# A change to a kernel

A Trainium2 kernel in Tile. Each change is traced through the code before it is run; then its result is given, and at the end why.

## The inputs

From the reference program:

~~~python
D_MODEL = 1024
BATCH = 1
SEQ = 256
DEPTH = 2
BLOCK = 128
EPS = 1e-6
ML_HEADS = 4
ML_HEAD_DIM = 128
ML_WIDTH = ML_HEADS * ML_HEAD_DIM
ML_CONV = 4
SG_GROUPS = 4
SG_GROUP_DIM = 128
SG_WIDTH = SG_GROUPS * SG_GROUP_DIM
FOX_HEADS = 4
FOX_HEAD_DIM = 128
FOX_WIDTH = FOX_HEADS * FOX_HEAD_DIM
DIFF_HEADS = 4
DIFF_QK_DIM = 64
DIFF_V_DIM = 128
DIFF_WIDTH = DIFF_HEADS * DIFF_V_DIM
ROPE_THETA = 500000.0
ROPE_DIMS = DIFF_QK_DIM // 4
D_FF = 2816
N_EXPERTS = 8
TOP_K = 2
D_FF_EXPERT = 3584
EVEN_SPLITS = (ML_WIDTH, ML_WIDTH, ML_WIDTH, ML_WIDTH, 2 * ML_HEADS, SG_WIDTH, SG_WIDTH)
ODD_SPLITS = (FOX_WIDTH, FOX_WIDTH, FOX_WIDTH, FOX_HEADS,
              DIFF_HEADS * 2 * DIFF_QK_DIM, DIFF_HEADS * 2 * DIFF_QK_DIM, DIFF_WIDTH)
EVEN_PROJ = sum(EVEN_SPLITS)
ODD_PROJ = sum(ODD_SPLITS)
kernel_name = "hybrid_mlstm_gmlp_fox_diff_moe"
~~~

The reference program's inputs, by name, type and shape:

~~~text
x: float32 [1, 256, 1024]
even_norm_mix: float32 [1, 1024]
even_w_in: float32 [1, 1024, 3080]
even_ml_conv_w: float32 [1, 4, 1024]
even_ml_conv_b: float32 [1, 1024]
even_ml_gate_b: float32 [1, 2, 4]
even_ml_norm_g: float32 [1, 512]
even_sg_norm_g: float32 [1, 512]
even_sg_w: float32 [1, 4, 128, 128]
even_sg_b: float32 [1, 4, 128]
even_w_out: float32 [1, 1024, 1024]
even_norm_ffn: float32 [1, 1024]
ffn_w_gate_up: float32 [1, 1024, 5632]
ffn_w_down: float32 [1, 2816, 1024]
odd_norm_mix: float32 [1, 1024]
odd_w_in: float32 [1, 1024, 3076]
odd_fox_f_b: float32 [1, 4]
odd_diff_lambda: float32 [1, 4, 64]
odd_diff_norm_g: float32 [1, 128]
odd_w_out: float32 [1, 1024, 1024]
odd_norm_ffn: float32 [1, 1024]
moe_w_router: float32 [1, 1024, 8]
moe_w_gate_up: float32 [1, 8, 1024, 7168]
moe_w_down: float32 [1, 8, 3584, 1024]
final_norm: float32 [1024]
~~~

## The kernel

This version passes the check below. Parts that the changes do not touch are left out, as marked.

~~~python
import math
from contextlib import ExitStack, contextmanager
import numpy as np
import concourse.bass as bass
import concourse.tile as tile
from concourse import mybir
from concourse._compat import with_exitstack
F32 = mybir.dt.float32
F32R = mybir.dt.float32r
BF16 = mybir.dt.bfloat16
I32 = mybir.dt.int32
AF = mybir.ActivationFunctionType
OP = mybir.AluOpType
AX = mybir.AxisListType
PSUM = bass.MemoryType.PSUM
D = 1024
S = 256
H = 4
EPS = 1e-6
DFF = 2816
NE = 8
# ... lines 22 to 32 stand in the diff
C_CONVW = 32
C_CONVB = 64
C_SGB = 72
C_MLG = 76
C_DNG = 80
C_GI = 81
C_GF = 82
C_FF = 83
C_COS = 84
C_SIN = 100
N_CONST = 116
@with_exitstack
def body(ctx: ExitStack, tc: tile.TileContext, x_in, cst_in, lam_in, sgg_in, sgw_in, eg_in, fg_in, wr_in, fin_in,
         ew_s, ew_t, ew_o, ff_gu, ff_d, ow_s, ow_t, ow_o, moe_gu, moe_d, out):
    nc = tc.nc
    PE, ACT, DVE, POOL, SP = nc.tensor, nc.scalar, nc.vector, nc.gpsimd, nc.sync
    const = ctx.enter_context(tc.tile_pool(name="const", bufs=1))
    main = ctx.enter_context(tc.tile_pool(name="main", bufs=1))
    hl_p = ctx.enter_context(tc.tile_pool(name="hl", bufs=HL_BUFS))
    raw_p = ctx.enter_context(tc.tile_pool(name="raw", bufs=1))
    pre_stack = ctx.enter_context(ExitStack())
    pre = pre_stack.enter_context(tc.tile_pool(name="pre", bufs=1, side="right"))
    ring = [(raw_p, f"raw{i}") for i in range(RAW_BUFS)]
    spare = [ring.pop() for _ in range(SPARE)]
    def more_slots(n):
        p = ctx.enter_context(tc.tile_pool(name=f"raw_{len(ring)}", bufs=1, reuse_waits="tile"))
        ring.extend((p, f"raw{len(ring)}") for _ in range(n))
    def take(shape, dt, keep=False):
        p, name = slot = ring.pop(0)
        if not keep:
            ring.append(slot)
        r = p.tile(shape, dt, name=name)
        return (r, slot) if keep else r
    def load(*srcs):
        r, slot = take([128, 1024], F32, keep=True)
        n = 1024 // len(srcs)
        for i, src in enumerate(srcs):
            SP.dma_start(r[:, i * n:(i + 1) * n], src)
        return r, slot
    def split(half, cuts=1):
        r, slot = half
        hi = hl_p.tile([128, 1024], F32R, name="whi")
        p, name = spare[0]
        lo = p.tile([128, 1024], F32R, name=name)
        ring.append(spare.pop(0))
        spare.append(slot)
        n = 1024 // cuts
        for i in range(0, 1024, n):
# ... lines 81 to 98 stand in the diff
                hi, lo, done = split(raw, cuts)
            n = 2048 // k
            for i in range(k // 2):
                tiles.append((hi[:, i * n:(i + 1) * n], lo[:, i * n:(i + 1) * n]))
        if log is not None:
            log.append(done)
        return tiles
    def mm3(o, a, b, first, last):
# ... lines 107 to 112 stand in the diff
        return pair[0][:, k, sl], pair[1][:, k, sl]
    TS = (slice(0, 128), slice(128, 256))
    NS = (slice(0, 512), slice(512, 1024))
    cst = const.tile([128, N_CONST], F32, name="cst")
    ACT.dma_start(cst, cst_in)
    x_sb, x_slots = zip(*(take([128, D], F32, keep=True) for _ in range(2)))
    w0 = []
    for n in range(2):
        for t in range(2):
            SP.dma_start(x_sb[t][:, NS[n]], x_in[:, t, NS[n]])
        w0.append(load(ew_s[0][n]))
# ... lines 124 to 126 left out
    POOL.memset(ident, 0.0)
    POOL.affine_select(ident, ident, pattern=[[-1, 128]], base=0, channel_multiplier=1,
                       compare_op=OP.not_equal, fill=1.0)
    ones = const.tile([128, 128], F32, name="ones")
    DVE.memset(ones, 1.0)
    mhalf = const.tile([128, 8], F32, name="mhalf")
    ACT.activation(mhalf, ones[:, :8], AF.Copy, scale=-0.5)
# ... lines 134 to 136 left out
    POOL.affine_select(sel, ones[:4, None, :128].to_broadcast([4, 4, 128]), pattern=[[-1, 4], [0, 128]], base=0,
                       channel_multiplier=1, compare_op=OP.is_equal, fill=0.0)
    def junk(n, pool=pre):
        return pool.tile([128, 512], BF16, name="junk")[:, :n]
    def rms_scale(pool, ss, n, name, w, gain=1.0):
        ms = pool.tile([128, w], F32, name=name + "_ms")
        DVE.tensor_scalar(ms, ss, 1.0 / n, EPS, op0=OP.mult, op1=OP.add)
        r = pool.tile([128, w], F32, name=name + "_r")
        POOL.tensor_tensor(r, ms, mhalf[:, :w], op=OP.pow)
        if gain != 1.0:
            r2 = pool.tile([128, w], F32, name=name + "_r2")
            DVE.tensor_scalar(r2, r, gain, None, op0=OP.mult)
            return r2
        return r
    def scale_split(p, g, dst, k0, t):
        f = pre.tile([128, 4, 128], F32, name="ssplit", bufs=2)
        scaled = DVE.tensor_mul(f, p, g[:, :, None].to_broadcast([128, 4, 128]))
        hi, lo = (d[:, k0:k0 + 4, TS[t]] for d in dst)
        return scaled, ACT.activation(hi, f, AF.Copy), DVE.tensor_sub(lo, f, hi.bitcast(F32))
    @contextmanager
    def behind(*instructions):
        with ExitStack() as st:
            for i in instructions:
                st.enter_context(tc.issue_after(i.ins))
            yield
    class Norm:
        def __init__(self, psum, idx):
            self.psum, self.idx, self.n = psum, idx, 0
            self.hT = (main.tile([128, 8, 256], F32R, name="hTh"), main.tile([128, 8, 256], F32R, name="hTl"))
            self.ss = pre.tile([128, 2, 2], F32, name="nss", bufs=2)
        def half(self, t, n, added=None, mm=None):
# ... lines 168 to 170 left out
        def turn(self, t, n):
            xs = x_sb[t][:, NS[n]]
            p = self.psum.tile([128, 4, 128], F32, name="wk")
            for k in range(4):
                transpose(p[:, k], xs[:, k * 128:(k + 1) * 128])
            c0 = C_NORM + 8 * self.idx + 4 * n
            self.last = scale_split(p, cst[:, c0:c0 + 4], self.hT, 4 * n, t)
            if (t, n) != (1, 0):
                self.square(t, n)
# ... lines 180 to 198 left out
    def split_T(psum, y, dst, k0, t, scale=None):
        p = psum.tile([128, 4, 128], F32, name="wk")
# ... lines 201 to 208 left out
    def proj_tok(hT, src0, src1, psum, t_outer=False):
        acc = [psum.tile([128, 512], F32, name="acc") for _ in range(2)]
        w = []
        for kg, src in enumerate((src0, src1)):
# ... lines 213 to 222 left out
    def proj_chan(hT, src, psum, tag="acc", mid=None, **kw):
        acc = [psum.tile([128, 256], F32, name=tag) for _ in range(2)]
# ... lines 225 to 232 left out
    def gate_weights(pool, raw, width, groups):
        hi, lo = (pool.tile([128, 8, width], F32R, name=n) for n in ("gwh", "gwl"))
# ... lines 235 to 240 left out
    def gate_proj(gw, hT, psum, mid=None):
        g = psum.tile([gw[0].shape[2], 256], F32, name="wk")
# ... lines 243 to 250 left out
        ACT.activation(az, az, AF.Exp, scale=-1.0)
        ACT.activation(az, az, AF.Ln, bias=1.0)
        lf = pool.tile([n, 256], F32, name="lsf")
        DVE.tensor_scalar(lf, z, bias, 0.0, op0=OP.add, op1=OP.min)
        DVE.tensor_sub(lf, lf, az)
        return lf
    def x_add(acc, t, n):
        xs = x_sb[t][:, NS[n]]
        return DVE.tensor_add(xs, acc, xs)
    def out_proj(yT, src, psum, done):
        acc = [[psum.tile([128, 512], F32, name="acc") for _ in range(2)] for _ in range(2)]
# ... lines 262 to 268 left out
        for t in range(2):
            for n in range(2):
                for k in range(4, 8):
                    mm = mm3(acc[t][n], cols(yT, k, TS[t]), (w[k][0][:, NS[n]], w[k][1][:, NS[n]]), False, k == 7)
                with behind(*wait):
                    added = x_add(acc[t][n], t, n)
                wait = done(t, n, added, mm) or ()
    def even_mixer(psum, pool, nm):
        hT = nm.hT
        qk = []
        for i in range(4):
            if i == 0:
                acc = proj_chan(hT, None, psum, after=nm.lasts, loaded=w0, cuts=2)
                nm.bcast()
            else:
                with behind(*nm.last):
                    acc = proj_chan(hT, ew_s[i], psum)
# ... lines 286 to 327 left out
        ACT.activation(fl_r, fl_r, AF.Exp, scale=-1.0)
        va = [pool.tile([128, 4, 129], F32, name=f"va{t}") for t in range(2)]
        acc = proj_tok(hT, ew_t[0], ew_t[1], psum)
        for t in range(2):
            DVE.memset(va[t][:, :, 128:129], 1.0)
            ACT.activation(va[t][:, :, 0:128], acc[t].rearrange("p (h d) -> p h d", h=4), AF.Copy,
                           scale=nm.r[:, t:t + 1])
        cp = psum.tile([128, 2, 3, 4], F32, name="wk")
# ... lines 336 to 345 left out
            mp = psum.tile([128, 4, 128], F32, name="wk")
# ... lines 347 to 354 left out
        kp = psum.tile([128, 4, 128], F32, name="wk")
# ... lines 356 to 361 left out
            c_ps = psum.tile([128, 2, 129], F32, name="wk")
# ... lines 363 to 368 left out
            sp = psum.tile([128, 4, 128], F32, name="wk")
# ... lines 370 to 375 left out
                n_ps = psum.tile([128, 2, 129], F32, name="wk")
# ... lines 377 to 382 left out
                    i_ps = psum.tile([128, 2, 129], F32, name="wk")
# ... lines 384 to 404 left out
        POOL.affine_select(sgm, sgm, pattern=[[0, 4], [1, 128]], base=0, channel_multiplier=-1,
                           compare_op=OP.is_ge, fill=0.0)
        sgg = pool.tile([128, 512], F32, name="sgg")
        SP.dma_start(sgg, sgg_in.to_broadcast([128, 512]))
        acc = proj_tok(hT, ew_t[2], ew_t[3], psum)
# ... lines 410 to 418 left out
            mp = psum.tile([128, 4, 128], F32, name="wk")
# ... lines 420 to 425 left out
        yT = (main.tile([128, 8, 256], F32R, name="yTh"), main.tile([128, 8, 256], F32R, name="yTl"))
        acc = proj_tok(hT, ew_t[4], ew_t[5], psum)
# ... lines 428 to 436 left out
        acc = proj_tok(hT, ew_t[6], ew_t[7], psum, t_outer=True)
# ... lines 438 to 444 left out
    def ffn(psum, pool, nm, done):
        hT = nm.hT
        acc = None
        NP = DFF // 256
        acts = {}
        def up(p):
            a = (pool.tile([128, 2, 256], F32R, name="ah", bufs=3), pool.tile([128, 2, 256], F32R, name="al", bufs=3))
            gu = []
# ... lines 453 to 456 left out
            for i in range(2):
                g, u = gu.pop(0) if gu else proj_chan(hT, ff_gu[2 * p + i], psum, "wk")
                gs = pool.tile([128, 256], F32, name="gs", bufs=2)
# ... lines 460 to 462 left out
                at = pool.tile([128, 256], F32, name="at", bufs=2)
# ... lines 464 to 468 left out
        def down(p):
            w = split_block(ff_d[p], 2)
            a = acts.pop(p)
            for k in range(2):
                for t in range(2):
                    for n in range(2):
                        mm3(acc[t][n], cols(a, k, TS[t]), (w[k][0][:, NS[n]], w[k][1][:, NS[n]]),
                            p == 0 and k == 0, False)
# ... lines 477 to 487 left out
        for p in range(NP):
            up(p)
            if p == 1:
                acc = [[psum.tile([128, 512], F32, name="acc") for _ in range(2)] for _ in range(2)]
# ... lines 492 to 494 left out
    def odd_mixer(psum, nm, release):
        hT = nm.hT
        stack = [ExitStack() for _ in range(3)]
        late, mid, pool = (st.enter_context(tc.tile_pool(name=n, bufs=1, side="right"))
# ... lines 499 to 504 left out
        after = [(nm.last[1], nm.added)]
# ... lines 506 to 508 left out
        for i in range(4):
            with behind(*(nm.last if i else ())):
                acc = proj_chan(hT, ow_s[i], psum, after=None if i else after)
# ... lines 512 to 548 left out
        def softmax_rows(lp, nk, n):
            lg = mid.tile([128, n, 256], F32, name="lg", bufs=3)
            mx = mid.tile([128, n], F32, name="mx", bufs=2)
            nm_ = mid.tile([128, n], F32, name="nm", bufs=2)
            sm = mid.tile([128, n], F32, name="sm", bufs=3)
# ... lines 554 to 563 left out
            p = psum.tile([128, 2, 128], F32, name="wk")
# ... lines 565 to 570 left out
        for t in range(2):
            nk = 128 * (t + 1)
            for hh in range(2):
                lp = psum.tile([128, 2, 256], F32, name="wk")
# ... lines 575 to 585 left out
        for i in range(2):
            acc = proj_tok(hT, ow_t[2 * i], ow_t[2 * i + 1], psum)
            d = mid.tile([128, 4, 256], F32, name=f"dT{i}")
            for t in range(2):
# ... lines 590 to 593 left out
                pr = mid.tile([128, 4, 8, 8], F32, name="pr", bufs=2)
# ... lines 595 to 600 left out
                p = psum.tile([128, 4, 128], F32, name="wk")
# ... lines 602 to 606 left out
        for t in range(2):
            nk = 128 * (t + 1)
            for hh in range(2):
                sm = []
                for j in range(2):
                    js = slice(64 * j, 64 * j + 64)
                    lp = psum.tile([128, 2, 256], F32, name="wk")
                    for i in range(2):
                        h = 2 * hh + i
                        PE.matmul(lp[:, i, :nk], dT[0][js, h, TS[t]], dT[1][js, h, :nk], start=True, stop=True)
                    sm.append(softmax_rows(lp, nk, 2))
                (pe0, rs0), (pe1, rs1) = sm
                r1 = mid.tile([128, 2], F32, name="r1", bufs=2)
                DVE.tensor_scalar(r1, rs1, nlam, None, op0=OP.mult)
                for i in range(2):
                    pd = pe0[:, i, :nk]
                    DVE.tensor_scalar(pd, pd, rs0[:, i:i + 1], None, op0=OP.mult)
                    DVE.scalar_tensor_tensor(pd, pe1[:, i, :nk], r1[:, i:i + 1], pd, op0=OP.mult, op1=OP.add)
# ... lines 625 to 627 left out
        yT = (main.tile([128, 8, 256], F32R, name="yTh"), main.tile([128, 8, 256], F32R, name="yTl"))
        def values(i, name, t_outer):
            acc = proj_tok(hT, ow_t[2 * i], ow_t[2 * i + 1], psum, t_outer)
            v = []
            for t in range(2):
                vt = late.tile([128, 4, 128], F32, name="val", bufs=3)
                ACT.activation(vt, acc[t].rearrange("p (h d) -> p h d", h=4), AF.Copy, scale=nm.r[:, t:t + 1])
                v.append(vt)
            return v
        def pv(P, v, t):
            o = psum.tile([128, 4, 128], F32, name="wk")
            for h in range(4):
                for b in range(t + 1):
                    PE.matmul(o[:, h], P[t, h][:, b], v[b][:, h], start=b == 0, stop=b == t)
            return o
        v = values(2, "fv", False)
        for t in range(2):
            o = pv(foxP, v, t)
            y = late.tile([128, 512], F32, name="t512", bufs=3)
            for hh in range(2):
                DVE.tensor_mul(y[:, hh * 256:(hh + 1) * 256].rearrange("p (h d) -> p h d", h=2), o[:, 2 * hh:2 * hh + 2],
                               foxR[t, hh][:, :, None].to_broadcast([128, 2, 128]))
            split_T(psum, y, yT, 0, t)
        v = values(3, "dv", True)
        for t in range(2):
            o = pv(dP, v, t)
            ss = late.tile([128, 4], F32, name="dss", bufs=2)
            for h in range(4):
                ACT.activation(junk(128), o[:, h], AF.Square, accum_out=ss[:, h:h + 1])
            r = rms_scale(late, ss, 128, "d", 4, 1.0 - LAMBDA_INIT)
            y = late.tile([128, 512], F32, name="t512", bufs=3)
            DVE.tensor_mul(y.rearrange("p (h d) -> p h d", h=4), o, r[:, :, None].to_broadcast([128, 4, 128]))
            split_T(psum, y, yT, 4, t, cst[:, C_DNG:C_DNG + 1].to_broadcast([128, 4]))
        stack[0].close()
        return yT
# ... lines 663 to 672 stand in the diff
            POOL.affine_select(self.tri, ones, pattern=[[1, 128]], base=0, channel_multiplier=-1,
                               compare_op=OP.is_gt, fill=0.0)
            self.hh = main.tile([128, 2, D], F32R, name="hTh")
            self.hl = main.tile([128, 2, D], F32R, name="hTl")
            self.gr = pool.tile([128, 2, 8, 2], F32, name="gr")
            self.selm = pool.tile([128, 2, 8], F32, name="selm")
            self.pos = pool.tile([128, 2, 8], F32, name="pos")
            self.ss = pool.tile([128, 2, 2], F32, name="rss")
            bank = psum.tile([128, 2, 128], F32, name="acc")
# ... lines 682 to 687 stand in the diff
                self.split(t, n)
                if n == 1:
                    with behind(self.split_done):
                        return self.rank(0),
            elif n == 0:
                self.position(0)
                self.oh = self.one_hot(0, 0)
                self.split(t, n)
                return self.marked,
            else:
                with behind(mm):
                    a = self.transposed(1, 0)
                turned = [self.copied[0]]
                self.early = [self.squared, added]
                with behind(*self.copied):
                    b = self.transposed(1, 1)
                turned += [self.copied[0]]
# ... lines 705 to 711 stand in the diff
                self.split(1, 1)
                with behind(self.split_done):
                    self.rank(1)
                with behind(last, filled):
                    last = self.busy(3)
                with behind(last):
# ... lines 718 to 725 stand in the diff
                i = PE.matmul(self.spare, ones, ones, start=True, stop=True)
            return i
        def transposed(self, t, n):
            p = self.psum.tile([128, 4, 128], F32, name="wk")
            for k in range(4):
                i = transpose(p[:, k], x_sb[t][:, 512 * n + k * 128:512 * n + (k + 1) * 128])
            xT = self.rt.tile([128, 4, 128], F32, name="xT", bufs=2)
            self.copied = [i, ACT.activation(xT, p, AF.Copy)]
            return xT
        def logits(self, t, n, xT):
            for k in range(4):
                i = PE.matmul(self.lp[t], xT[:, k], wr[:, 4 * n + k], start=n == 0 and k == 0,
                              stop=n == 1 and k == 3)
            return i
        def split(self, t, n):
            xs = x_sb[t][:, NS[n]]
            with behind(self.copied[1]):
# ... lines 743 to 761 stand in the diff
            last = PE.matmul(pp[:, t], self.tri, self.selm[:, t], start=True, stop=t == 0)
            if t:
# ... lines 764 to 784 stand in the diff
            lg, lr = rt.tile([128, 2, 8], F32, name="rl2"), self.lg
            for t in range(2):
                DVE.tensor_scalar(lg[:, t], lr[:, t], r[:, t:t + 1], None, op0=OP.mult)
            mx = rt.tile([128, 2], F32, name="rmx")
            DVE.reduce_max(mx, lg, axis=AX.X)
            DVE.tensor_sub(lg, lg, mx[:, :, None].to_broadcast([128, 2, 8]))
            ACT.activation(lg, lg, AF.Exp)
            DVE.tensor_mul(lg, lg, self.selm)
# ... lines 793 to 993 stand in the diff
        ss = pool.tile([128, 2, 2], F32, name="fss")
        ms = pool.tile([128, 2], F32, name="fms")
        r = pool.tile([128, 2], F32, name="fr")
        xf = [tmp[:, NS[t]] for t in range(2)]
        o = [pool.tile([128, 512], F32, name=n) for n in ("ah", "al")]
        for t in range(2):
            ACT.activation(junk, x_sb[t][:, NS[0]], AF.Square, accum_out=ss[:, t, 0:1])
            DVE.tensor_scalar(ms[:, t:t + 1], ss[:, t, 0:1], 1.0 / D, EPS, op0=OP.mult, op1=OP.add)
            POOL.tensor_mul(xf[t], x_sb[t][:, NS[0]], fbc[:, NS[0]])
        ACT.activation(junk, x_sb[0][:, NS[1]], AF.Square, accum_out=ss[:, 0, 1:2])
        x1 = x_sb[1][:, NS[1]]
        last = DVE.scalar_tensor_tensor(o[1], x1, 1.0, x1, op0=OP.mult, op1=OP.mult, accum_out=ss[:, 1, 1:2])
        for t in range(2):
            POOL.tensor_scalar(ms[:, t:t + 1], ss[:, t, 1:2], 1.0 / D, ms[:, t:t + 1], op0=OP.mult, op1=OP.add)
            POOL.tensor_tensor(r[:, t:t + 1], ms[:, t:t + 1], mhalf[:, 0:1], op=OP.pow)
        for t in range(2):
            rows = out[t * 128:(t + 1) * 128]
            ACT.activation(xf[t], xf[t], AF.Copy, scale=r[:, t:t + 1])
            ACT.dma_start(rows[:, NS[0]], xf[t])
            with behind(last):
                DVE.scalar_tensor_tensor(o[t], x_sb[t][:, NS[1]], r[:, t:t + 1], fbc[:, NS[1]], op0=OP.mult, op1=OP.mult)
            SP.dma_start(rows[:, NS[1]], o[t])
    def release(stage):
        more_slots(SLOTS[stage])
    with tc.tile_pool(name="psA", bufs=4, space=PSUM) as psum:
        nm = Norm(psum, 0)
        nm.lasts = []
        for n in range(2):
            for t in range(2):
                nm.turn(t, n)
            nm.lasts.append(nm.last)
        nm.square(1, 0)
        with behind(*nm.last):
            nm.scales()
        with tc.tile_pool(name="even", bufs=1, side="right") as pool:
            yT = even_mixer(psum, pool, nm)
        nm = Norm(psum, 1)
        out_proj(yT, ew_o, psum, nm.half)
        with tc.tile_pool(name="ffn", bufs=1, side="right") as pool:
            nm2 = Norm(psum, 2)
            ffn(psum, pool, nm, nm2.half)
        yT = odd_mixer(psum, nm2, release)
        pre_stack.close()
        moe = ctx.enter_context(tc.tile_pool(name="moe", bufs=1, side="right"))
        with tc.tile_pool(name="rt", bufs=1, side="right") as rt_p:
            with behind(*nm2.last):
                rt = Router(psum, moe, rt_p)
            release(2)
            out_proj(yT, ow_o, psum, rt.half)
    ring.extend(x_slots)
    psum = ctx.enter_context(tc.tile_pool(name="psB", bufs=1, space=PSUM, reuse_waits="tile"))
    class Ps:
        def tile(self, shape, dt, name):
            return psum.tile(shape, dt, name=name, bufs={"tr": 2, "gu": 4}.get(name, 1))
# ... lines 1048 to 1058 stand in the diff
    return w.reshape(2, 2, 2, 128, n, 512).transpose(4, 0, 1, 3, 2, 5).reshape(2 * n, 2, 128, 1024)
def _k8(w):
    n = w.shape[1] // 256
    return w.reshape(2, 4, 128, n, 256).transpose(3, 0, 2, 1, 4).reshape(n, 2, 128, 1024)
def _k2(w):
    return w.reshape(w.shape[0] // 256, 2, 128, 1024)
def _lay(i):
    f = np.float32
    a = {}
    a["x"] = i["x"].reshape(2, 128, D).transpose(1, 0, 2)
    cst = np.zeros((128, N_CONST), f)
# ... lines 1070 to 1080 left out
    ang = np.arange(S, dtype=f)[:, None] * inv[None, :]
# ... lines 1082 to 1101 left out
    a["moe_gu"] = i["moe_w_gate_up"][0].reshape(NE, 2, 2, 2, 128, 2, NJ, 512).transpose(
        0, 6, 5, 1, 2, 4, 3, 7).reshape(NE, NJ, 2, 2, 2, 128, 1024)
    a["moe_d"] = i["moe_w_down"][0].reshape(NE, 14, 2, 128, 1024)
    return a
def kernel(**inputs):
# ... lines 1107 to 1112 left out
    for name, a in _lay({k: np.asarray(v) for k, v in inputs.items()}).items():
        a = np.ascontiguousarray(a)
        arrays[f"in_{name}_dram"] = a
        args.append(nc.dram_tensor(f"in_{name}_dram", a.shape, _mybir.dt.from_np(a.dtype), kind="ExternalInput").ap())
    args.append(nc.dram_tensor("out_0_dram", (S, D), _mybir.dt.from_np(np.dtype("float32")),
# ... lines 1118 to 1122 left out
~~~

## The check

Each version is built for the chip and then run in the instruction-level simulator with its race detector on. The run must end, and the outputs must be finite and agree with the reference within bounds. A version can fail by a data race, a semaphore race, a deadlock, NaN or inf, wrong values, a read of memory that it has not written, or a refusal by the build. The simulator fills memory that was never written with NaN and refuses most reads of bytes that still belong to an earlier tile. Tile gives a tile its slot at its first write; tiles of one tag take their slots in the order in which the code first writes them, while other ready work may be reordered; a deadlock over slots is found when the kernel is built. The race detector takes semaphore waits and drains, with what follows from them, as order. Queue order serves between TensorE's matmuls and transposes, except in the row-tile case below; on another engine it does not order a compute instruction's write after an earlier compute instruction's read, whatever the distance. It also counts as data races, when nothing orders them, two engines on one PSUM bank and 32-partition quadrant, reads included; two matmuls from different row tiles of one tiling mode into one bank and quadrant; and two Pool instructions in which different Q7 cores both read or both write the same 16 partitions, the cores being counted from each operand's start partition. A wait on an engine's compute instruction covers its earlier compute instructions. Most reads of SBUF or PSUM bytes last written under another tensor's name are refused, padding included.

## Change 1, to the kernel above

~~~diff
--- before.py
+++ after.py
@@ -22,11 +22,12 @@
 DFE = 3584
 NJ = DFE // 512
 CAP = 128
+NARROW = 64
 NEG = -1.0e30
 HL_BUFS = 6
 RAW_BUFS = 16
 SPARE = 2
-SLOTS = (6, 6, 7)
+SLOTS = (6, 6, 6)
 LOOKAHEAD = 2
 LAMBDA_INIT = 0.8 - 0.6 * math.exp(-0.3 * 1)
 C_NORM = 0
@@ -81,18 +82,15 @@
             done = (ACT.activation(hi[:, i:i + n], r[:, i:i + n], AF.Copy),
                     DVE.tensor_sub(lo[:, i:i + n], r[:, i:i + n], hi[:, i:i + n].bitcast(F32)))
         return hi, lo, done
-    def split_cols(srcs):
-        raws = [[load(*(src[k, :, NS[n]] for k in range(2))) for src in srcs] for n in range(2)]
+    def whole_block(src, k):
         tiles = []
-        for half in raws:
-            tiles.append([])
-            for raw in half:
-                hi, lo, done = split(raw, 2)
-                tiles[-1] += [(hi[:, NS[k]], lo[:, NS[k]]) for k in range(2)]
-        return tiles, done
+        for h in range(2):
+            r = take([128, 1024], F32)
+            SP.dma_start(r, src[h])
+            n = 2048 // k
+            tiles += [r[:, i * n:(i + 1) * n] for i in range(k // 2)]
+        return tiles
     def split_block(src, k, after=None, loaded=None, cuts=1, log=None):
-        if k == 0:
-            return split_cols(src)
         tiles = []
         for h, raw in enumerate(loaded or [load(src[h]) for h in range(2)]):
             with behind(*(after[h] if after else ())):
@@ -107,6 +105,8 @@
         PE.matmul(o, a[0], b[0], start=first, stop=False)
         PE.matmul(o, a[0], b[1], start=False, stop=False)
         return PE.matmul(o, a[1], b[0], start=False, stop=last)
+    def mm64(o, half, a, b, first, last):
+        return PE.matmul(o[64 * half:64 * half + 64], a, b, start=first, stop=last)
     def transpose(o, i, n=128):
         return PE.transpose(o, i, ident[:n, :n])
     def cols(pair, k, sl):
@@ -663,10 +663,10 @@
     class Router:
         def __init__(self, psum, pool, rt):
             self.psum, self.pool, self.rt, self.n = psum, pool, rt, 0
-            self.slots = pool.tile([128, 128], F32, name="slots")
-            self.number_slots(0)
+            self.slots = pool.tile([128, 2, 128], F32, name="slots")
+            self.number_slots(0, 0)
             DVE.tensor_mul(wr, wr, cst[:, C_NORM + 24:C_NORM + 32, None].to_broadcast([128, 8, 8]))
-            self.low = rt.tile([128, 8, 8], F32, name="low")
+            self.low = pool.tile([128, 8, 8], F32, name="low")
             POOL.affine_select(self.low, ones[:, None, :8].to_broadcast([128, 8, 8]), pattern=[[1, 8], [-1, 8]],
                                base=0, channel_multiplier=0, compare_op=OP.is_gt, fill=0.0)
             self.tri = rt.tile([128, 128], F32, name="tri")
@@ -682,6 +682,11 @@
             self.spare, lp = bank[:, 1], bank[:, 0].rearrange("p (a b) -> p a b", b=8)
             self.lp, self.pp = [lp[:, t] for t in range(2)], lp[:, 2:4]
             self.lg = pool.tile([128, 2, 8], F32, name="rlg")
+            self.iota = pool.tile([128, 8], F32, name="iota")
+            POOL.iota(self.iota, pattern=[[1, 8]], base=0, channel_multiplier=0, allow_small_or_imprecise_dtypes=True)
+            self.places = pool.tile([128, 8], F32, name="places")
+            POOL.iota(self.places, pattern=[[1, 4], [4, 2]], base=0, channel_multiplier=0,
+                      allow_small_or_imprecise_dtypes=True)
         def half(self, t, n, added, mm):
             if t == 0:
                 self.logits(t, n, self.transposed(t, n))
@@ -705,7 +710,7 @@
                 with behind(*self.copied):
                     self.logits(1, 0, a)
                     last = self.logits(1, 1, b)
-                self.xp = [self.psum.tile([128, 256], F32, name=n) for n in ["wk"] * 4 + ["acc"] * 3]
+                self.xp = [self.psum.tile([128, 128], F32, name=n) for n in ["wk"] * 4 + ["acc"] * 3]
                 for k, p in enumerate(self.xp):
                     with behind(turned[k >= 3]):
                         filled = self.gather(k, p, self.oh, 0)
@@ -718,8 +723,11 @@
                     last = self.position(1)
                 with behind(last):
                     self.busy(1)
-        def number_slots(self, half):
-            POOL.iota(self.slots, pattern=[[1, 128]], base=128 * half, channel_multiplier=0,
+        def number_slots(self, wide, narrow):
+            POOL.iota(self.slots[:, 0], pattern=[[1, 128]], base=wide, channel_multiplier=0,
+                      allow_small_or_imprecise_dtypes=True)
+            pattern = [[1, 128]] if narrow else [[0, 2], [1, NARROW]]
+            POOL.iota(self.slots[:, 1], pattern=pattern, base=narrow, channel_multiplier=0,
                       allow_small_or_imprecise_dtypes=True)
         def busy(self, n):
             for _ in range(n):
@@ -743,19 +751,21 @@
                 ACT.activation(self.hh[:, t, NS[n]], xs, AF.Copy)
                 self.squared = ACT.activation(junk(512, self.rt), xs, AF.Square, accum_out=self.ss[:, n, t:t + 1])
             self.split_done = DVE.tensor_sub(self.hl[:, t, NS[n]], xs, self.hh[:, t, NS[n]].bitcast(F32))
-        def rank(self, t):
-            rt, lg = self.rt, self.lg[:, t]
-            DVE.tensor_copy(lg, self.lp[t])
-            other = lg[:, None, :].to_broadcast([128, 8, 8])
-            own = lg[:, :, None].to_broadcast([128, 8, 8])
-            gt = rt.tile([128, 8, 8], F32, name="gt", bufs=2)
-            eq = rt.tile([128, 8, 8], F32, name="eq", bufs=2)
+        def ranked(self, pool, out, v):
+            other = v[:, None, :].to_broadcast([128, 8, 8])
+            own = v[:, :, None].to_broadcast([128, 8, 8])
+            gt = pool.tile([128, 8, 8], F32, name="gt", bufs=2)
+            eq = pool.tile([128, 8, 8], F32, name="eq", bufs=2)
             DVE.tensor_tensor(eq, other, own, op=OP.is_equal)
             DVE.tensor_tensor(gt, other, own, op=OP.is_gt)
             DVE.tensor_mul(eq, eq, self.low)
             DVE.tensor_add(gt, gt, eq)
+            DVE.reduce_sum(out, gt, axis=AX.X)
+        def rank(self, t):
+            rt, lg = self.rt, self.lg[:, t]
+            DVE.tensor_copy(lg, self.lp[t])
             rank = rt.tile([128, 8], F32, name="rank", bufs=2)
-            DVE.reduce_sum(rank, gt, axis=AX.X)
+            self.ranked(rt, rank, lg)
             return DVE.tensor_scalar(self.selm[:, t], rank, 1.5, None, op0=OP.is_lt)
         def position(self, t):
             pp = self.pp
@@ -764,21 +774,20 @@
                 last = PE.matmul(pp[:, t], ones[:, :128], self.selm[:, 0], start=False, stop=True)
             DVE.tensor_copy(self.pos[:, t], pp[:, t])
             return last
-        def one_hot(self, ep, t, oh=None):
+        def one_hot(self, i, t, oh=None):
             if oh is None:
-                oh = self.pool.tile([128, 2, 2, 128], F32R, name="oh")
-            for i in range(2):
-                e = 2 * ep + i
-                self.marked = DVE.tensor_scalar(oh[:, t, i], self.slots, self.pos[:, t, e:e + 1],
-                                                self.selm[:, t, e:e + 1], op0=OP.is_equal, op1=OP.mult)
+                oh = self.pool.tile([128, 2, 128], F32R, name="oh", bufs=2)
+            pos, selm = (self.pos, self.selm) if i == 0 else (self.pos_p, self.selm_p)
+            self.marked = DVE.tensor_scalar(oh[:, t], self.slots[:, i % 2], pos[:, t, i:i + 1],
+                                            selm[:, t, i:i + 1], op0=OP.is_equal, op1=OP.mult)
             return oh
         def gather(self, k, p, oh, t):
             for src in (self.hh, self.hl):
-                i = PE.matmul(p, src[:, t, k * 128:(k + 1) * 128], oh[:, t].rearrange("p a b -> p (a b)"),
+                i = PE.matmul(p, src[:, t, k * 128:(k + 1) * 128], oh[:, t, :p.shape[-1]],
                               start=t == 0 and src is self.hh, stop=t == 1 and src is self.hl)
             return i
         def gates(self):
-            rt, gr = self.pool, self.gr
+            rt = self.pool
             s = rt.tile([128, 2], F32, name="rsum")
             DVE.tensor_add(s, self.ss[:, 0], self.ss[:, 1])
             r = rms_scale(rt, s, D, "r", 2)
@@ -793,201 +802,264 @@
             sm = rt.tile([128, 2], F32, name="rsm")
             DVE.reduce_sum(sm, lg, axis=AX.X)
             DVE.reciprocal(sm, sm)
-            DVE.tensor_mul(gr[:, :, :, 0], lg, sm[:, :, None].to_broadcast([128, 2, 8]))
-            DVE.tensor_copy(gr[:, :, :, 1], r[:, :, None].to_broadcast([128, 2, 8]))
-            cm = rt.tile([128, 9], F32, name="cm")
-            DVE.tensor_add(cm[:, :8], self.pos[:, 1], self.selm[:, 1])
-            DVE.reduce_max(cm[:, 8:], cm[:, :8], axis=AX.X)
-            self.cnt = rt.tile([128, 1], I32, name="cnt")
-            DVE.tensor_copy(self.cnt, cm[:, 8:])
-    def experts(psum, pool, rt, half, first=False):
+            DVE.tensor_mul(lg, lg, sm[:, :, None].to_broadcast([128, 2, 8]))
+            DVE.tensor_copy(self.gr[:, :, 0, 0], lg[:, :, 0])
+            DVE.tensor_copy(self.gr[:, :, :, 1], r[:, :, None].to_broadcast([128, 2, 8]))
+            self.gate = lg
+        def order(self, psum):
+            pool = self.pool
+            p = psum.tile([128, 8], F32, name="tr")
+            for t in range(2):
+                PE.matmul(p, ones, self.selm[:, t], start=t == 0, stop=t == 1)
+            n = pool.tile([128, 2, 8], F32, name="count")
+            DVE.tensor_copy(n[:, 0], p)
+            DVE.tensor_copy(n[:, 1], p)
+            DVE.memset(n[:, 1, 0:1], 4.0 * S)
+            rank = pool.tile([128, 8], F32, name="erank")
+            self.ranked(pool, rank, n[:, 1])
+            over = pool.tile([128, 8], F32, name="over")
+            DVE.tensor_scalar(over, rank, 3.5, float(CAP - NARROW), op0=OP.is_gt, op1=OP.mult)
+            DVE.tensor_add(over, over, n[:, 0])
+            most = pool.tile([128, 1], F32, name="most")
+            DVE.reduce_max(most, over, axis=AX.X)
+            self.full = pool.tile([128, 1], I32, name="full")
+            DVE.tensor_copy(self.full, most)
+            has = pool.tile([128, 8, 8], F32, name="has")
+            DVE.tensor_tensor(has, rank[:, None, :].to_broadcast([128, 8, 8]),
+                              self.places[:, :, None].to_broadcast([128, 8, 8]), op=OP.is_equal)
+            pr = pool.tile([128, 8, 8], F32, name="gt", bufs=2)
+            DVE.tensor_mul(pr, has, self.iota[:, None, :].to_broadcast([128, 8, 8]))
+            idf = pool.tile([128, 8], F32, name="idf")
+            DVE.reduce_sum(idf, pr, axis=AX.X)
+            self.ids = pool.tile([128, 8], I32, name="ids")
+            DVE.tensor_copy(self.ids, idf)
+            self.pos_p = pool.tile([128, 2, 8], F32, name="pos_p")
+            self.selm_p = pool.tile([128, 2, 8], F32, name="selm_p")
+            for src, dst in ((self.pos, self.pos_p), (self.selm, self.selm_p), (self.gate, self.gr[:, :, :, 0])):
+                for t in range(2):
+                    pr = pool.tile([128, 8, 8], F32, name="gt", bufs=2)
+                    DVE.tensor_mul(pr, has, src[:, t, None, :].to_broadcast([128, 8, 8]))
+                    DVE.reduce_sum(dst[:, t], pr, axis=AX.X)
+    def experts(psum, pool, rt, first=False):
         nonlocal x_sb
-        X, OH, G, ACTS, Y = {}, {}, {}, {}, {}
-        steps = [(e, j) for e in range(NE) for j in range(NJ)]
+        OH, G, X, ACTS, Y = {}, {}, {}, {}, {}
+        narrow = [first and i % 2 == 1 for i in range(NE)]
+        steps = [(i, j) for i in range(NE) for j in range(NJ)]
+        ids = {0: 0}
         blocks = []
-        for i in range(len(steps) + 1):
-            if i < len(steps):
-                blocks += [(moe_gu[steps[i] + (gu, kg)], 4) for gu in range(2) for kg in range(2)]
-            if i:
-                e, j = steps[i - 1]
-                blocks += [(moe_d[e, 2 * j + b], 2) for b in range(2)]
-        blocks[-2:] = [([src for src, _ in blocks[-2:]], 0)]
+        for s in range(len(steps) + 1):
+            if s < len(steps):
+                i, j = steps[s]
+                order = [(gu, kg) for gu in range(2) for kg in range(2)]
+                if narrow[i]:
+                    order = [(gu, kg) for kg in range(2) for gu in range(2)]
+                blocks += [(i, moe_gu, (j, gu, kg), 4) for gu, kg in order]
+            if s:
+                i, j = steps[s - 1]
+                blocks += [(i, moe_d, (2 * j + b,), 2) for b in range(2)]
         ready, log, used = [], [], []
         def after_split(n):
             i = len(used) + n - 1
             return behind(*(log[i] if 0 <= i < len(log) else ()))
+        def prepare(**kw):
+            i, weights, at, k = blocks.pop(0)
+            if i not in ids:
+                ids[i] = nc.values_load(rt.ids[0:1, i:i + 1], engines=(SP.engine,), min_val=0, max_val=NE - 1)
+            src = weights[(ids[i],) + at]
+            if narrow[i]:
+                log.append(())
+                ready.append(whole_block(src, k))
+            else:
+                ready.append(split_block(src, k, log=log, **kw))
         def run_ahead():
             while blocks and len(ready) <= LOOKAHEAD:
-                ready.append(split_block(*blocks.pop(0), log=log, cuts=1 + (len(blocks) < 3)))
+                prepare()
         def next_block():
             run_ahead()
             used.append(0)
             return ready.pop(0)
-        def one_hot(ep, start=0):
+        def one_hot(i, start=0):
             for t in range(start, 2):
-                OH[ep] = rt.one_hot(ep, t, rt.oh if t else None)
-                rt.oh = OH[ep]
-        def gather(ep, begun=()):
-            xt = [main.tile([128, 8, 256], F32R, name=n) for n in ("yTh", "yTl")]
-            ps = {}
+                OH[i] = rt.one_hot(i, t, rt.oh if t else None)
+                rt.oh = OH[i]
+        def gather(i, begun=()):
+            n = NARROW if narrow[i] else 128
+            if narrow[i]:
+                xt = [pool.tile([128, 8, n], F32, name="xw")]
+            else:
+                xt = [main.tile([128, 8, n], F32R, name=name) for name in ("yTh", "yTl")]
             for k in range(8):
                 if k < len(begun):
-                    ps[k] = begun[k]
-                elif k not in ps:
-                    p = psum.tile([128, 2, 256], F32, name="gu" if ep == 0 and k in (2, 4) else "tr")
-                    ps[k], ps[k + 1] = p[:, 0], p[:, 1]
+                    p = begun[k]
+                else:
+                    if k % 4 == 0 or k == len(begun):
+                        bank = psum.tile([128, 4, n], F32, name="tr")
+                    p = bank[:, k % 4]
                 for t in range(1 if k < len(begun) else 0, 2):
-                    rt.gather(k, ps[k], OH[ep], t)
+                    rt.gather(k, p, OH[i], t)
                 g = cst[:, C_NORM + 24 + k:C_NORM + 25 + k]
-                ACT.activation(xt[0][:, k], ps[k], AF.Copy, scale=g)
-                last = DVE.scalar_tensor_tensor(xt[1][:, k], ps[k], g, xt[0][:, k].bitcast(F32),
-                                                op0=OP.mult, op1=OP.subtract)
-            X[ep] = xt
+                last = ACT.activation(xt[0][:, k], p, AF.Copy, scale=g)
+                if not narrow[i]:
+                    last = DVE.scalar_tensor_tensor(xt[1][:, k], p, g, xt[0][:, k].bitcast(F32),
+                                                    op0=OP.mult, op1=OP.subtract)
+            X[i] = xt
             return last
-        def slot_scales(ep):
-            p = psum.tile([128, 2, 2], F32, name="tr")
-            g = pool.tile([128, 2, 2], F32, name="gs", bufs=2)
-            for i in range(2):
-                for t in range(2):
-                    PE.matmul(p[:, i], OH[ep][:, t, i].bitcast(F32), rt.gr[:, t, 2 * ep + i], start=t == 0, stop=t == 1)
-            DVE.tensor_copy(g, p)
-            for i in range(2):
-                G[2 * ep + i] = g[:, i]
-        def back(ep):
-            oh = OH.pop(ep)
-            p = psum.tile([128, 2, 2, 128], F32, name="tr")
-            for i in range(2):
-                for t in range(2):
-                    transpose(p[:, i, t], oh[:, t, i].bitcast(F32))
-            ACT.activation(rt.ot, p, AF.Copy)
-        def gate_up(e, j):
-            xt = X[e // 2]
-            es = TS[e % 2]
-            ps = []
-            for gu in range(2):
+        def slot_scales(i):
+            p = psum.tile([128, 2], F32, name="tr")
+            G[i] = pool.tile([128, 2], F32, name="gs", bufs=2)
+            for t in range(2):
+                PE.matmul(p, OH[i][:, t].bitcast(F32), rt.gr[:, t, i], start=t == 0, stop=t == 1)
+            DVE.tensor_copy(G[i], p)
+        def back(i):
+            oh = OH.pop(i)
+            p = psum.tile([128, 2, 128], F32, name="tr")
+            for t in range(2):
+                transpose(p[:, t], oh[:, t].bitcast(F32))
+            ACT.activation(rt.ot[:, i % 2], p, AF.Copy)
+        def gate_up(i, j):
+            xt, ps = X[i], []
+            if narrow[i]:
+                p = psum.tile([128, 512], F32, name="gu")
+                ps.append(p)
+                for kg in range(2):
+                    w = [next_block(), next_block()]
+                    for k in range(4):
+                        kk = kg * 4 + k
+                        for gu in range(2):
+                            mm64(p, gu, xt[0][:, kk], w[gu][k], kk == 0, kk == 7)
+            for gu in range(0 if narrow[i] else 2):
                 p = psum.tile([128, 512], F32, name="gu")
                 for kg in range(2):
                     w = next_block()
                     for k in range(4):
                         kk = kg * 4 + k
-                        mm3(p, cols(xt, kk, es), w[k], kk == 0, kk == 7)
+                        mm3(p, cols(xt, kk, slice(0, 128)), w[k], kk == 0, kk == 7)
                     if (gu, kg) == (0, 0):
                         for f in late:
                             f()
                         late.clear()
                 ps.append(p)
-            if (e, j) == (0, 0):
-                late.append(lambda: (slot_scales(0), activate(e, j, ps), turn(e, j)))
+            if (i, j) == (0, 0):
+                late.append(lambda: (slot_scales(0), activate(i, j, ps), turn(i, j)))
             else:
-                if e % 2 == 0 and j == 0:
-                    slot_scales(e // 2)
-                activate(e, j, ps)
-        def activate(e, j, ps):
-            r = G[e][:, 1:2]
+                if j == 0:
+                    slot_scales(i)
+                activate(i, j, ps)
+        def activate(i, j, ps):
+            r = G[i][:, 1:2]
             at = pool.tile([128, 512], F32, name="at")
-            with after_split(0):
-                ACT.activation(at, ps[0], AF.Silu, scale=r)
-            with after_split(1):
-                DVE.scalar_tensor_tensor(at, ps[1], r, at, op0=OP.mult, op1=OP.mult)
-            ACTS[e, j] = at
+            if narrow[i]:
+                p, lower, upper = ps[0], slice(0, NARROW), slice(NARROW, 128)
+                with after_split(0):
+                    ACT.activation(at[upper], p[lower], AF.Silu, scale=r[lower])
+                with after_split(1):
+                    DVE.scalar_tensor_tensor(at[lower], p[upper], r[upper], at[upper], op0=OP.mult, op1=OP.mult)
+            else:
+                with after_split(0):
+                    ACT.activation(at, ps[0], AF.Silu, scale=r)
+                with after_split(1):
+                    DVE.scalar_tensor_tensor(at, ps[1], r, at, op0=OP.mult, op1=OP.mult)
+            ACTS[i, j] = at
         late = []
-        def turn(e, j):
-            at = ACTS[e, j]
-            tp = psum.tile([128, 4, 128], F32, name="tr")
+        def turn(i, j):
+            at = ACTS[i, j]
+            n = NARROW if narrow[i] else 128
+            tp = psum.tile([128, 4, n], F32, name="tr")
             for k in range(4):
-                transpose(tp[:, k], at[:, k * 128:(k + 1) * 128])
-            if (e, j) == steps[-1]:
-                a = take([128, 2, 4, 128], F32R)
-                a = [a[:, 0], a[:, 1]]
+                transpose(tp[:, k], at[:n, k * 128:(k + 1) * 128], n)
+            if narrow[i]:
+                a = [pool.tile([128, 4, n], F32, name="ah")]
+                with after_split(1):
+                    ACT.activation(a[0], tp, AF.Copy)
             else:
-                a = [pool.tile([128, 4, 128], F32R, name=n) for n in ("ah", "al")]
-            with after_split(1):
-                ACT.activation(a[0], tp, AF.Copy)
-                DVE.tensor_sub(a[1], tp, a[0].bitcast(F32))
-            ACTS[e, j] = a
-        def down(e, j):
+                a = [pool.tile([128, 4, n], F32R, name=name) for name in ("ah", "al")]
+                with after_split(1):
+                    ACT.activation(a[0], tp, AF.Copy)
+                    DVE.tensor_sub(a[1], tp, a[0].bitcast(F32))
+            ACTS[i, j] = a
+        def down(i, j):
             if j == 0:
-                Y[e] = [psum.tile([128, 512], F32, name=f"dn{n}") for n in range(2)]
-            a = ACTS.pop((e, j))
+                Y[i] = [psum.tile([128, 512], F32, name=f"dn{n}") for n in range(1 if narrow[i] else 2)]
+            a = ACTS.pop((i, j))
             last = j == NJ - 1
-            if (e, j) == steps[-1]:
-                w, done = next_block()
-                y = []
-                for n in range(2):
-                    for k in range(4):
-                        mm = mm3(Y[e][n], cols(a, k, slice(0, 128)), w[n][k], False, k == 3)
-                    with behind(*done):
-                        y.append(gated(e, n))
-                with behind(mm):
-                    scatter(e, 0, y[0])
-                scatter(e, 1, y[1])
-                return
             for b in range(2):
                 w = next_block()
                 order = [(k, n) for k in range(2) for n in range(2)]
-                if last and b == 1:
+                if last and b == 1 and not narrow[i]:
                     order = [(k, n) for n in range(2) for k in range(2)]
                 for k, n in order:
-                    mm3(Y[e][n], cols(a, 2 * b + k, slice(0, 128)), (w[k][0][:, NS[n]], w[k][1][:, NS[n]]),
-                        j == 0 and b == 0 and k == 0, last and b == 1 and k == 1)
-            if last:
+                    start, stop = j == 0 and b == 0 and k == 0, last and b == 1 and k == 1
+                    if narrow[i]:
+                        mm64(Y[i][0], n, a[0][:, 2 * b + k], w[k][:, NS[n]], start, stop)
+                    else:
+                        mm3(Y[i][n], cols(a, 2 * b + k, slice(0, 128)), (w[k][0][:, NS[n]], w[k][1][:, NS[n]]),
+                            start, stop)
+            if last and narrow[i]:
+                scatter_narrow(i)
+            elif last:
                 for n in range(2):
-                    scatter(e, n, gated(e, n))
-        def gated(e, n):
-            if e == NE - 1:
-                y = take([128, 2, 512], F32R)
-                y = y[:, 0], y[:, 1]
-            else:
-                y = [pool.tile([128, 4, 128], F32R, name=i).rearrange("p k n -> p (k n)") for i in ("ah", "al")]
-            g = G[e][:, 0:1]
-            ACT.activation(y[0], Y[e][n], AF.Copy, scale=g)
-            DVE.scalar_tensor_tensor(y[1], Y[e][n], g, y[0].bitcast(F32), op0=OP.mult, op1=OP.subtract)
+                    scatter(i, n, gated(i, n))
+        def gated(i, n):
+            y = [pool.tile([128, 4, 128], F32R, name=name).rearrange("p k n -> p (k n)") for name in ("ah", "al")]
+            g = G[i][:, 0:1]
+            ACT.activation(y[0], Y[i][n], AF.Copy, scale=g)
+            DVE.scalar_tensor_tensor(y[1], Y[i][n], g, y[0].bitcast(F32), op0=OP.mult, op1=OP.subtract)
             return y
-        def scatter(e, n, y):
+        def scatter(i, n, y):
             for t in range(2):
-                p = psum.tile([128, 512], F32, name="gu" if e == NE - 1 else "tr")
-                PE.matmul(p, rt.ot[:, e % 2, t], y[0], start=True, stop=False)
-                PE.matmul(p, rt.ot[:, e % 2, t], y[1], start=False, stop=True)
+                p = psum.tile([128, 512], F32, name="tr")
+                PE.matmul(p, rt.ot[:, i % 2, t], y[0], start=True, stop=False)
+                PE.matmul(p, rt.ot[:, i % 2, t], y[1], start=False, stop=True)
                 x_add(p, t, n)
+        def scatter_narrow(i):
+            y = pool.tile([128, 512], F32, name="at")
+            ACT.activation(y, Y[i][0], AF.Copy, scale=G[i][:, 0:1])
+            ot = rt.ot[:, i % 2].bitcast(F32)
+            for t in range(2):
+                ps = [psum.tile([128, 512], F32, name="gu" if i == NE - 1 else "tr") for _ in range(2)]
+                for n in range(2):
+                    rows = slice(64 * n, 64 * n + 64)
+                    PE.matmul(ps[n], ot[rows, t], y[rows], start=True, stop=True)
+                for n in range(2):
+                    x_add(ps[n], t, n)
         prev = None
         if first:
-            ready.append(split_block(*blocks.pop(0), after=((), rt.early), log=log))
+            prepare(after=((), rt.early))
         else:
-            rt.number_slots(half)
-            ready.append(split_block(*blocks.pop(0), log=log))
+            rt.number_slots(CAP, NARROW)
+            prepare()
         one_hot(0, 1 if first else 0)
         last = gather(0, rt.xp if first else ())
         if first:
-            ready.append(split_block(*blocks.pop(0), after=([rt.marked], [last]), log=log))
+            prepare(after=([rt.marked], [last]))
             with behind(last):
                 rt.gates()
+                rt.order(psum)
                 run_ahead()
-        for e in range(NE):
+        for i in range(NE):
             for j in range(NJ):
-                gate_up(e, j)
-                if (e, j) == (0, NJ - 2) and first:
+                gate_up(i, j)
+                if (i, j) == (0, NJ - 2) and first:
                     rt.ot = take([128, 2, 2, 128], F32R, keep=True)[0]
                     x_sb = [take([128, D], F32, keep=True)[0] for _ in range(2)]
                     for t in range(2):
                         for n in range(2):
                             DVE.tensor_add(x_sb[t][:, NS[n]], rt.hh[:, t, NS[n]].bitcast(F32),
                                            rt.hl[:, t, NS[n]].bitcast(F32))
-                if e == NE - 1 and j == NJ - 2 and first:
+                if i == NE - 1 and j == NJ - 2 and first:
                     fin.extend(take([128, D], F32, keep=True)[0] for _ in range(2))
                     tc.keep_in_program_order(SP.dma_start(fin[0], fin_in.to_broadcast([128, D])))
-                if e % 2 == 0 and j == NJ - 2:
-                    back(e // 2)
-                if e % 2 == 1 and j == NJ - 3 and e + 1 < NE:
-                    one_hot((e + 1) // 2)
-                if e % 2 == 1 and j == NJ - 1 and e + 1 < NE:
-                    gather((e + 1) // 2)
+                if j == NJ - 2:
+                    back(i)
+                if j == NJ - 3 and i + 1 < NE:
+                    one_hot(i + 1)
+                if j == NJ - 1 and i + 1 < NE:
+                    gather(i + 1)
                 if prev is not None:
-                    if (e, j) == steps[-1]:
-                        turn(e, j)
                     down(*prev)
-                if (e, j) not in (steps[0], steps[-1]):
-                    turn(e, j)
-                prev = (e, j)
+                if (i, j) != steps[0]:
+                    turn(i, j)
+                prev = (i, j)
         down(*prev)
     def final_norm(psum, pool, fbc, tmp):
         junk = psum.tile([128, 512], F32, name="gu")
@@ -1048,11 +1120,11 @@
     ex = ctx.enter_context(tc.tile_pool(name="ex", bufs=1, side="right"))
     fin = []
     ps = Ps()
-    experts(ps, ex, rt, 0, True)
+    experts(ps, ex, rt, True)
     final_norm(ps, ex, *fin)
-    n_max = nc.values_load(rt.cnt[127:128, 0:1], min_val=0, max_val=S)
-    with tc.If(n_max > CAP):
-        experts(ps, ex, rt, 1)
+    fullest = nc.values_load(rt.full[0:1, 0:1], min_val=0, max_val=S + CAP)
+    with tc.If(fullest > CAP):
+        experts(ps, ex, rt)
         final_norm(ps, ex, *fin)
 def _k4(w):
     n = w.shape[1] // 512
~~~

### Trace

1. Hunks in order.
   - Constants: `NARROW = 64`, and `SLOTS` loses one 4 KiB slot.
   - `split_cols` goes. `whole_block` lets raw F32 slots serve directly as weights.
   - `mm64` writes a 64-partition half of a PSUM tile.
   - Router: `slots` becomes [128, 2, 128], `low` moves to `pool`, and `iota` and `places` are added. `xp` tiles are [128, 128], `oh` gets `bufs=2`, and `ranked` and `order` are new.
   - `experts`: one expert at a time, odd places narrow in the first pass, runtime ids through `values_load`. New tag `xw`, a cross-half `activate`, `scatter_narrow` with a second use of tag `at`, and the special last step removed.
   - Tail: `rt.full` decides the `tc.If`.

2. Placement: does the order of experts come out right? `places` with pattern `[[1, 4], [4, 2]]` gives 0,4,1,5,2,6,3,7. `DVE.memset(n[:, 1, 0:1], 4.0 * S)` puts expert 0 at rank 0, so `ids = {0: 0}` matches place 0. Ranks are unique through `low`. A rank above 3.5 gets 64 added before the maximum, so the second pass runs when a narrow expert exceeds 64 or a wide one exceeds 128. Second-pass slots are 128..255 and 64..191. A rank-4 expert has at least three others besides expert 0 with as many tokens, so at most 512/4 = 128. Coverage holds.

3. `order` runs after `rt_p` has closed: does it read a dead tile? `self.low` now sits in `pool` (moe); `selm`, `pos`, `gr`, `rlg` and the new tiles are there too. `rl2`, kept as `self.gate`, comes from `rt = self.pool`. None of these is in the closed pool.

4. Space. Freed: 4096 bytes. moe grows by slots 512, low 256, gt and eq 1024, has 256 and some 450 of small tiles, less `cm` and `cnt`: near 2.4 KiB. `ex` gains `xw` 2048, partly hidden where the larger `rt` pool stood. The two together are close to the freed slot. The full total cannot be formed from the printed lines.

5. Narrow one-hots: `[[0, 2], [1, NARROW]]` numbers 0..63 twice, so `oh` columns, `ot` rows and `G` partitions 64..127 duplicate 0..63. In `activate`, `r[upper]` therefore equals `r[lower]`. The DVE inputs `p[upper]` (PSUM) and `at[upper]` (SBUF) both start at partition 64, with only one tensor input from PSUM. Silu writes `at[upper]` before DVE reads it, and `turn` reads only `at[:64]`, which DVE wrote. Values agree.

6. PSUM flags of `mm64`: two groups are open in one bank, on quadrants 0–1 and 2–3. The Trainium skill states that the zero region is bank × written quadrants, so neither `start` clears the other's bits. They are column tiles, which may share a bank. In `scatter_narrow` the row tiles 0 and 64 go to `ps[0]` and `ps[1]`, two separate tiles, hence separate banks. That closes the collision question.

7. Weight order: narrow blocks are queued kg-major, and `w = [next_block(), next_block()]` reads gu 0 and gu 1 for one kg. `whole_block(src, 4)` gives four [128, 512] tiles; with k = 2, two [128, 1024] tiles. `log.append(())` keeps `after_split` indices aligned.

8. Tag `oh`, 2 slots: `one_hot(i+1)` at j = 4, `back(i)` at j = 5. `oh` of i+2 is first written at (i+1, 4), after `back(i)`. There is no cycle here.

9. Tag `at`: pool `ex` has `bufs=1` and no override is given, so there is one slot. Its writers are `activate` (`at = pool.tile([128, 512], F32, name="at")`) and now `scatter_narrow` (`y = pool.tile([128, 512], F32, name="at")`). Can `y` get the slot when it is needed?
   - First trips: (0,0) is activated and turned inside `late`. At (0,1), `gate_up` writes `at`, `down(0,0)` runs without touching `at`, and `turn(0,1)` reads it. Sound.
   - (1,0): prev is (0,6), wide. `gated` uses `ah` and `al`, whose last readers are already issued. Sound.
   - (2,0): prev is (1,6), narrow. `gate_up(2, 0)` calls `activate(2, 0, ps)`, and since (2,0) is not (0,0), it writes `at` at once. Then `down(1, 6)` reaches `scatter_narrow(1)`, whose ACT copy is the first write of `y` in the same tag.

10. What frees `at` of (2,0)? Its last reader is `turn(2, 0)`, which stands after `down(*prev)` in the loop: `if (i, j) != steps[0]: turn(i, j)`. So `y` waits for the transposes of `turn(2, 0)`. Might those be moved ahead, since other ready work may be reordered?

11. The transposes write `tp = psum.tile([128, 4, n], F32, name="tr")`. Before that in code order, `scatter_narrow(1)` makes four tiles with `name="gu" if i == NE - 1 else "tr"`; for i = 1 that is `tr`. Tiles of one tag are first written in code order, so `tp` of (2,0) must follow those four. Each of them is first written by a matmul reading `y[rows]`. The ring is: `y` needs the slot of `at` (2,0); that needs the `turn(2, 0)` transposes; those need `tp`, after the scatter's `tr` tiles; those need `y`. Nothing in it depends on data or timing. The two `tr` slots do not help, since order rather than count binds.

12. Does another narrow expert escape? (4,0) and (6,0) repeat the ring. For i = 7, `down(*prev)` follows the loop, `turn(7, 6)` has already read `at`, and the tag is `gu`: free there. The second pass has no narrow expert.

13. Remaining: `values_load` on SP for i = 1 reads `ids`, written in `order` during the first expert, well before. Of `bank`, `gather` with 7 begun tiles writes only `bank[:, 3]` and reads only that. Register use of the id loads, seven in each pass, cannot be judged from the printed lines.

14. Weighing: the ring over `at` and `tr` at step (2,0) is certain on every schedule that keeps tag order, and it is found while the kernel is built, before any value or race can show. The tight space sum and the unseen register limits are only possibilities. A deadlock over slots is forecast.

Verdict before the run: it deadlocks (chance of passing: 5 in 100).

### Result

The version deadlocked.

~~~text
DeadlockException: Deadlock detected!
Tile oh_7997 (needed by I-7998, InstTensorScalarPtr from kernel.py::781) is waiting for a slot of tag 'oh' (without tag= or offset=, a tile's tag is its name) of pool 'moe' (bufs=2); all of that tag's slots are held by oh_6298, oh_7246.
Tile at_6646 (needed by I-6647, InstActivation from kernel.py::1016) is waiting for a slot of tag 'at' (without tag= or offset=, a tile's tag is its name) of pool 'ex' (bufs=1); all of that tag's slots are held by at_6611.
Tile whi_6907 (needed by I-6909, InstActivation from kernel.py::82) is waiting for a slot of tag 'whi' (without tag= or offset=, a tile's tag is its name) of pool 'hl' (bufs=6); all of that tag's slots are held by whi_6723, whi_6727, whi_6747, whi_6751, whi_6883, whi_6887.
Tile raw0_7090 (needed by I-7091, InstDMACopy from kernel.py::71) is waiting for a slot of tag 'raw0' (without tag= or offset=, a tile's tag is its name) of pool 'raw' (bufs=1); all of that tag's slots are held by raw0_6724.
If the tiles on a line above must be live at the same time, raise bufs= for their tag or give some of them another tag.
  line 1191, in kernel: with _tile.TileContext(nc) as tc:
~~~

## Trying a fix

Steps 9 to 11 found this. The second line is its ring: at_6646, likely the tile y of scatter_narrow, waits for at_6611, likely that of activate(2, 0), in the one slot. The whi, raw0 and oh lines are queued behind it. A slot outside that ring is needed: al is idle then.

~~~diff
--- before.py
+++ after.py
@@ -1013,5 +1013,5 @@
                 x_add(p, t, n)
         def scatter_narrow(i):
-            y = pool.tile([128, 512], F32, name="at")
+            y = pool.tile([128, 512], F32, name="al")
             ACT.activation(y, Y[i][0], AF.Copy, scale=G[i][:, 0:1])
             ot = rt.ot[:, i % 2].bitcast(F32)
~~~

Narrow experts never write al, so y waits only for the previous wide expert's scatter, and turn(2, 0) takes al after y in code order. Both are 2048 bytes per partition, so space does not grow; final_norm already puts an F32 tile there. The same order serves places 3, 5 and 7. The risk is a fault in the runtime ids, registers or cross-half steps that the deadlock hid. Chance of passing: 71 in 100.

The patched version passed the check.

The run confirms that renaming `y` clears the deadlock and that nothing hidden behind it fails the check; the patched version was not run on a chip. The patch cures the fault and gives up no part of the change. The patch's hunk header puts the ACT copy of `scatter_narrow` at line 1016, the line that the message names for at_6646, so that tile is `y`. Place 7 differs from places 3 and 5: no `turn` follows its scatter, but `final_norm` takes `al`. Naming `y` `ah` looks workable too, but was not run.

## Why change 1 failed

Tiles of one tag are first written in code order, and a slot is free only after its holder's last reader. A temporary must therefore not wait for a reader that is itself queued behind the temporary's consumers. The rule comes from the stated tag order and the order of the code. Before the change only `activate` wrote `at`, and the scatter took its inputs from `ah` and `al`, or for the last expert from slots of `take`, so no scatter waited for a later `turn`.

On a chip. The build stops while the instructions are being ordered, so no program exists and nothing reaches a chip.

The trace in hindsight. The forecast was right. Steps 9 to 11 decided it, and they hold.

Recounted: 512/4 = 128 for the rank-4 expert; second-pass slots 128..255 and 64..191; two halves times two `t` give four `tr` tiles; `one_hot` at j = 4 and `back` at j = 5.

The `oh` wait in the message does not contradict step 8, since its holders are likely stuck behind the ring. The pass of the patched version settles the space sum of step 4 and the register count of step 13, both left open there because deciding lines were not printed. The escape of i = 7 in step 12 was not run separately.

To carry over. When a change allocates a new temporary under an existing tag whose slots are all held, one or several, list in code order each holder, its last reader and every tag that reader must itself wait for. If, for every slot, that reader stands later in the code than the temporary and needs a tile queued behind the temporary's own consumers, the build deadlocks.
